# Residual input load into x2 moved from the sync queue to the gpsimd queue as zero fill plus accumulating DMA

A Trainium2 kernel in raw Bass, reviewed for correctness before it was run.

## The reference

~~~python
import math
import jax, jax.numpy as jnp
from jax import lax
import numpy as np
D_MODEL = 2048
BATCH = 1
SEQ = 256
DEPTH = 1
HEAD_DIM = 64
D_MIX = D_MODEL
N_MIX_HEADS = D_MIX // HEAD_DIM
N_CONV_GROUPS = N_MIX_HEADS // 4
N_FOX_HEADS = (N_MIX_HEADS - N_CONV_GROUPS) // 2
N_NSA_HEADS = N_MIX_HEADS - N_CONV_GROUPS - N_FOX_HEADS
NSA_GROUP = 4
N_NSA_KV = N_NSA_HEADS // NSA_GROUP
D_FOX = N_FOX_HEADS * HEAD_DIM
D_NSA = N_NSA_HEADS * HEAD_DIM
D_NSA_KV = N_NSA_KV * HEAD_DIM
D_CONV = N_CONV_GROUPS * HEAD_DIM
IN_SPLITS = (D_FOX, D_FOX, D_FOX, N_FOX_HEADS,
             D_NSA, D_NSA_KV, D_NSA_KV, D_NSA_KV, D_NSA_KV, D_NSA_KV, D_NSA_KV, 3 * N_NSA_HEADS,
             D_CONV, D_CONV)
D_IN = sum(IN_SPLITS)
D_FF = 4 * D_MODEL
Q_BLOCK = 128
CMP_LEN = 32
CMP_STRIDE = 16
SEL_LEN = 64
N_SEL = 16
WINDOW = 512
CONV_WIDTH = 31
N_BUCKETS = 32
MAX_DISTANCE = 128
EPS = 1e-6
NEG = -1e30
BIG = 1e9
kernel_name = "hybrid_fox_nsa_conformer_adaln_trunk"
def rms_norm(x, g):
    xf = x.astype(jnp.float32)
    y = xf * lax.rsqrt(jnp.mean(xf * xf, axis=-1, keepdims=True) + EPS)
    return (y * g.astype(jnp.float32)).astype(x.dtype)
def layer_norm(x, g, b):
    xf = x.astype(jnp.float32)
    mu = jnp.mean(xf, axis=-1, keepdims=True)
    var = jnp.mean(jnp.square(xf - mu), axis=-1, keepdims=True)
    y = (xf - mu) * lax.rsqrt(var + EPS) * g.astype(jnp.float32) + b.astype(jnp.float32)
    return y.astype(x.dtype)
def masked_softmax(s, mask):
    p = jax.nn.softmax(jnp.where(mask, s, NEG), axis=-1)
    return jnp.where(mask, p, 0.0)
def t5_bucket(dist):
    n = jnp.maximum(dist, 0)
    max_exact = N_BUCKETS // 2
    nf = jnp.maximum(n, 1).astype(jnp.float32)
    large = max_exact + (jnp.log(nf / max_exact) / math.log(MAX_DISTANCE / max_exact)
                         * (N_BUCKETS - max_exact)).astype(jnp.int32)
    large = jnp.minimum(large, N_BUCKETS - 1)
    return jnp.where(n < max_exact, n, large)
def qk_bias(table, dist):
    q_len, k_len = dist.shape
    b = table[t5_bucket(dist)]
    return b.reshape(q_len, k_len, N_NSA_KV, NSA_GROUP).transpose(2, 3, 0, 1)
def fox_attention(q, k, v, log_f):
    B, S, H, Dh = q.shape
    scale = Dh ** -0.5
    Fh = jnp.cumsum(log_f, axis=1).transpose(0, 2, 1)
    kpos = jnp.arange(S)
    def block(i):
        t0 = i * Q_BLOCK
        qpos = t0 + jnp.arange(Q_BLOCK)
        qb = lax.dynamic_slice_in_dim(q, t0, Q_BLOCK, axis=1)
        Fq = lax.dynamic_slice_in_dim(Fh, t0, Q_BLOCK, axis=2)
        s = jnp.einsum('bqhd,bkhd->bhqk', qb, k, preferred_element_type=jnp.float32) * scale
        s = s + Fq[..., :, None] - Fh[..., None, :]
        p = masked_softmax(s, kpos[None, :] <= qpos[:, None])
        return jnp.einsum('bhqk,bkhd->bqhd', p.astype(v.dtype), v)
    out = lax.map(block, jnp.arange(S // Q_BLOCK))
    return out.transpose(1, 0, 2, 3, 4).reshape(B, S, H * Dh)
def nsa_attention(q, kc, vc, ks, vs, kw, vw, gates, w_cmp_k, w_cmp_v, pos_cmp, rel_bias):
    B, S, H, Dh = q.shape
    G, R = N_NSA_KV, NSA_GROUP
    scale = Dh ** -0.5
    n_cmp = (S - CMP_LEN) // CMP_STRIDE + 1
    n_sel = S // SEL_LEN
    n_top = min(N_SEL, n_sel)
    T = n_top * SEL_LEN
    cidx = jnp.arange(n_cmp)[:, None] * CMP_STRIDE + jnp.arange(CMP_LEN)[None, :]
    cmp_end = cidx[:, -1]
    pos = pos_cmp[None, None, :, None, :]
    k_cmp = jnp.einsum('bnlgd,lde->bnge', kc[:, cidx] + pos, w_cmp_k)
    v_cmp = jnp.einsum('bnlgd,lde->bnge', vc[:, cidx] + pos, w_cmp_v)
    sel_start = jnp.arange(n_sel) * SEL_LEN
    overlap = ((cidx[:, 0][:, None] < sel_start[None, :] + SEL_LEN)
               & (cmp_end[:, None] >= sel_start[None, :])).astype(jnp.float32)
    ks_t = ks.transpose(0, 2, 1, 3)
    vs_t = vs.transpose(0, 2, 1, 3)
    pad = ((0, 0), (WINDOW, 0), (0, 0), (0, 0))
    kw_pad = jnp.pad(kw, pad)
    vw_pad = jnp.pad(vw, pad)
    table = rel_bias.astype(jnp.float32)
    tbl_g = table.reshape(N_BUCKETS, G, R).transpose(1, 0, 2)
    gates = gates.reshape(B, S, H, 3)
    gather = jax.vmap(jax.vmap(lambda a, ix: a[ix]))
    lookup = jax.vmap(lambda tb, bk: tb[bk], in_axes=(0, 1), out_axes=1)
    j = jnp.arange(n_sel)
    def block(i):
        t0 = i * Q_BLOCK
        qpos = t0 + jnp.arange(Q_BLOCK)
        qg = lax.dynamic_slice_in_dim(q, t0, Q_BLOCK, axis=1).reshape(B, Q_BLOCK, G, R, Dh)
        gb = lax.dynamic_slice_in_dim(gates, t0, Q_BLOCK, axis=1).reshape(B, Q_BLOCK, G, R, 3)
        s_c = jnp.einsum('bqgrd,bngd->bgrqn', qg, k_cmp, preferred_element_type=jnp.float32) * scale
        s_c = s_c + qk_bias(table, qpos[:, None] - cmp_end[None, :])
        p_c = masked_softmax(s_c, cmp_end[None, :] <= qpos[:, None])
        o_c = jnp.einsum('bgrqn,bngd->bqgrd', p_c.astype(v_cmp.dtype), v_cmp)
        imp = jnp.einsum('bgrqn,nj->bgqj', p_c, overlap)
        cur = qpos // SEL_LEN
        forced = (j[None, :] == 0) | (j[None, :] == cur[:, None]) | (j[None, :] == cur[:, None] - 1)
        valid = sel_start[None, :] <= qpos[:, None]
        imp = jnp.where(forced, BIG, jnp.where(valid, imp, NEG))
        _, top = lax.top_k(imp, n_top)
        tok = (top[..., None] * SEL_LEN + jnp.arange(SEL_LEN)).reshape(B, G, Q_BLOCK, T)
        flat = tok.reshape(B, G, Q_BLOCK * T)
        k_sel = gather(ks_t, flat).reshape(B, G, Q_BLOCK, T, Dh)
        v_sel = gather(vs_t, flat).reshape(B, G, Q_BLOCK, T, Dh)
        b_sel = lookup(tbl_g, t5_bucket(qpos[None, None, :, None] - tok))
        s_s = jnp.einsum('bqgrd,bgqtd->bgrqt', qg, k_sel, preferred_element_type=jnp.float32) * scale
        s_s = s_s + b_sel.transpose(0, 1, 4, 2, 3)
        p_s = masked_softmax(s_s, (tok <= qpos[None, None, :, None])[:, :, None])
        o_s = jnp.einsum('bgrqt,bgqtd->bqgrd', p_s.astype(v_sel.dtype), v_sel)
        kwb = lax.dynamic_slice_in_dim(kw_pad, t0, WINDOW + Q_BLOCK, axis=1)
        vwb = lax.dynamic_slice_in_dim(vw_pad, t0, WINDOW + Q_BLOCK, axis=1)
        kpos = t0 - WINDOW + jnp.arange(WINDOW + Q_BLOCK)
        dist = qpos[:, None] - kpos[None, :]
        s_w = jnp.einsum('bqgrd,bkgd->bgrqk', qg, kwb, preferred_element_type=jnp.float32) * scale
        s_w = s_w + qk_bias(table, dist)
        p_w = masked_softmax(s_w, (dist >= 0) & (dist < WINDOW) & (kpos[None, :] >= 0))
        o_w = jnp.einsum('bgrqk,bkgd->bqgrd', p_w.astype(vwb.dtype), vwb)
        g = jax.nn.sigmoid(gb.astype(jnp.float32))
        out = g[..., 0:1] * o_c + g[..., 1:2] * o_s + g[..., 2:3] * o_w
        return out.astype(q.dtype)
    out = lax.map(block, jnp.arange(S // Q_BLOCK))
    return out.transpose(1, 0, 2, 3, 4, 5).reshape(B, S, H * Dh)
def conformer_conv(a, gate, w_dw, b_dw, ln_g, ln_b):
    u = a * jax.nn.sigmoid(gate)
    y = lax.conv_general_dilated(u, w_dw[:, None, :], window_strides=(1,),
                                 padding=[(CONV_WIDTH - 1, 0)],
                                 dimension_numbers=('NWC', 'WIO', 'NWC'),
                                 feature_group_count=u.shape[-1])
    y = layer_norm(y + b_dw, ln_g, ln_b)
    return jax.nn.silu(y)
def split_in(z):
    pts = np.cumsum(np.array(IN_SPLITS))[:-1].tolist()
    return jnp.split(z, pts, axis=-1)
def setup_inputs(seed: int = 0) -> dict:
    key = jax.random.key(seed)
    ks = jax.random.split(key, 24)
    n = jax.random.normal
    f32 = jnp.float32
    L, Dh = CMP_LEN, HEAD_DIM
    return {
        "x": n(ks[0], (BATCH, SEQ, D_MODEL), f32),
        "c": n(ks[1], (BATCH, D_MODEL), f32),
        "w_mod": n(ks[2], (DEPTH, D_MODEL, 6 * D_MODEL), f32) * (0.5 * D_MODEL ** -0.5),
        "b_mod": n(ks[3], (DEPTH, 6 * D_MODEL), f32) * 0.02,
        "norm1_g": 1.0 + 0.05 * n(ks[4], (DEPTH, D_MODEL), f32),
        "w_in": n(ks[5], (DEPTH, D_MODEL, D_IN), f32) * D_MODEL ** -0.5,
        "b_f": jax.random.uniform(ks[6], (DEPTH, N_FOX_HEADS), f32, 3.0, 6.0),
        "w_cmp_k": n(ks[7], (DEPTH, L, Dh, Dh), f32) * (L * Dh) ** -0.5,
        "w_cmp_v": n(ks[8], (DEPTH, L, Dh, Dh), f32) * (L * Dh) ** -0.5,
        "pos_cmp": n(ks[9], (DEPTH, L, Dh), f32) * 0.5,
        "conv_w": n(ks[10], (DEPTH, CONV_WIDTH, D_CONV), f32) * CONV_WIDTH ** -0.5,
        "conv_b": n(ks[11], (DEPTH, D_CONV), f32) * 0.02,
        "conv_ln_g": 1.0 + 0.05 * n(ks[12], (DEPTH, D_CONV), f32),
        "conv_ln_b": n(ks[13], (DEPTH, D_CONV), f32) * 0.02,
        "w_out": n(ks[14], (DEPTH, D_MIX, D_MODEL), f32) * D_MIX ** -0.5,
        "norm2_g": 1.0 + 0.05 * n(ks[15], (DEPTH, D_MODEL), f32),
        "w_mlp1": n(ks[16], (DEPTH, D_MODEL, D_FF), f32) * D_MODEL ** -0.5,
        "w_mlp2": n(ks[17], (DEPTH, D_FF, D_MODEL), f32) * D_FF ** -0.5,
        "rel_bias": n(ks[18], (N_BUCKETS, N_NSA_HEADS), f32) * 0.5,
        "final_g": 1.0 + 0.05 * n(ks[19], (D_MODEL,), f32),
    }
def reference(x, c, w_mod, b_mod, norm1_g, w_in, b_f, w_cmp_k, w_cmp_v, pos_cmp,
              conv_w, conv_b, conv_ln_g, conv_ln_b, w_out, norm2_g, w_mlp1, w_mlp2,
              rel_bias, final_g):
    B, S, _ = x.shape
    c_act = jax.nn.silu(c)
    for l in range(DEPTH):
        mod = (c_act @ w_mod[l] + b_mod[l])[:, None, :]
        sh1, sc1, g1, sh2, sc2, g2 = jnp.split(mod, 6, axis=-1)
        h = rms_norm(x, norm1_g[l]) * (1.0 + sc1) + sh1
        (fq, fk, fv, ff, nq, kc, vc, ksl, vsl, kwn, vwn, ng, ca, cg) = split_in(h @ w_in[l])
        hd = lambda t: t.reshape(B, S, -1, HEAD_DIM)
        log_f = jax.nn.log_sigmoid(ff.astype(jnp.float32) + b_f[l].astype(jnp.float32))
        o_fox = fox_attention(hd(fq), hd(fk), hd(fv), log_f)
        o_nsa = nsa_attention(hd(nq), hd(kc), hd(vc), hd(ksl), hd(vsl), hd(kwn), hd(vwn), ng,
                              w_cmp_k[l], w_cmp_v[l], pos_cmp[l], rel_bias)
        o_conv = conformer_conv(ca, cg, conv_w[l], conv_b[l], conv_ln_g[l], conv_ln_b[l])
        mixed = jnp.concatenate([o_fox, o_nsa, o_conv], axis=-1)
        x = x + g1 * (mixed @ w_out[l])
        h = rms_norm(x, norm2_g[l]) * (1.0 + sc2) + sh2
        x = x + g2 * (jnp.square(jax.nn.relu(h @ w_mlp1[l])) @ w_mlp2[l])
    return rms_norm(x, final_g)
_drawn_inputs = setup_inputs
def setup_inputs(seed=0):
    import zlib
    import numpy as np
    out = dict(_drawn_inputs(seed))
    spreads = {}
    factors = {'norm1_g': 6.885,
     'b_f': 4.004,
     'conv_b': 29.718,
     'conv_ln_g': 24.863,
     'conv_ln_b': 62.929,
     'rel_bias': 2.702,
     'norm2_g': 4.973,
     'pos_cmp': 3.029}
    for name, (base, spread) in spreads.items():
        noise = np.random.default_rng([zlib.crc32(name.encode()), seed]).standard_normal(out[name].shape)
        drawn = base * np.exp(spread * noise) if base else spread * noise
        out[name] = __import__('jax').numpy.asarray(drawn.astype(out[name].dtype))
    for name, factor in factors.items():
        out[name] = (out[name] * factor).astype(out[name].dtype)
    return out
~~~

## The kernel before

This version passed the check below.

Parts that the change does not touch are left out, as marked.

~~~python
import math
from contextlib import ExitStack
import numpy as np
import concourse.bass as bass
from concourse import mybir
P = 128
D = 2048
S = 256
TT = S // P
KT = D // P
FF = 4 * D
HD = 64
NFOX = 12
NNSA = 12
NKV = 3
NCMP = 15
NCMP0 = 7
CMP_STRIDE = 16
CMP_LEN = 32
CONV_W = 31
CT = 4
D_CONV = CT * P
GW = 512
TAIL = 176
NB = 32
NEG = -1e30
SCALE = 8.0
EPS = 1e-6
QUARTERS = 4
HALVES = 8
N_IN = 11
FCOLS = NFOX * HD
COL_G = NFOX
COL_V = COL_G + 3 * NNSA
NCOLS = 2 * GW + TAIL - FCOLS
CA, CG, FV, FE, NQ, NS, NC, FA, FB, FC, TL = range(N_IN)
STRAIGHT = (FV, FE, TL)
OPEN_LONG = {FA: 3, FB: 0, FC: 1, TL: 2}
OPEN_LATE = {CA: 3, CG: 0, FV: 1, FE: 2}
UNITS = [(g, 0, 1, g % 4, True, g not in OPEN_LONG) for g in range(N_IN)]
# ... lines 41 to 45 left out
N_UNITS = len(UNITS)
COPIED = [u for u, (g, q, n, _, _, closed) in enumerate(UNITS) if closed and q + n < 4]
ADDED = [u for u, (g, q, n, _, _, closed) in enumerate(UNITS) if closed and q + n == 4]
BEFORE = [max((w for w in range(u) if UNITS[w][3] == UNITS[u][3]), default=None) for u in range(N_UNITS)]
IN_QUARTERS = [(g, q) for g, first, n, *_ in UNITS for q in range(first, first + n)]
N_IN_Q = len(IN_QUARTERS)
FIRST_HALF = [2 * sum(unit[2] for unit in UNITS[:u]) for u in range(N_UNITS + 1)]
HALF_AT = [(u, j) for u, unit in enumerate(UNITS) for j in range(2 * unit[2])]
IN_HALVES = 2 * N_IN_Q
FIRST_GROUPS = 4
HALF_AT[0:8] = [(n % 4, n // 4) for n in range(8)]
UNIT_END = [5 + u if u < 4 else FIRST_HALF[u + 1] for u in range(N_UNITS)]
# ... lines 58 to 60 left out
G_OUT = N_IN
G_MLP = G_OUT + 4
N_GROUPS = G_MLP + 8 * QUARTERS
BPAD = 384
ARENA = 68 * 1024 + 512
AT_XN = 47 * 1024 - 512
VECTOR_TAPS = [18, 22, 26]
SCALAR_TAPS = [tap for tap in range(CONV_W) if tap not in VECTOR_TAPS]
SUMS = 4 + 8
TAP_HALF = FIRST_HALF[ADDED[1] + 1] + 6
FOX_AT = 72
FOX_STEPS = NFOX + 1
NSA_STEPS = 2 * NNSA + 1
OUT_HALVES = 32
OUT_ITEMS = [(2, 0), (2, 1), (2, 2), (3, 0), (3, 1), (3, 2), (0, 0), (0, 1), (0, 2), (1, 0), (1, 1), (1, 2), (0, 6),
# ... lines 76 to 79 left out
OUT_PAIR = (1, 0, 2, 3)
EARLY_PAIR = (None, None, 1, 0)
OUT_END = [last_half(i, range(8)) for i in range(4)]
EARLY_END = [last_half(i, range(3)) for i in range(4)]
LAST_OUT = IN_HALVES + OUT_HALVES - 1
BY_TILE = 4
RAW_B = (1, 2, 3)
PRE_ITEMS = 4
NSA_ITEM = dict(zip([0, 2, 3, 4, 6, 7, 8, 10, 11, 12, 14, 15, 16, 18, 20, 22], range(PRE_ITEMS, 20)))
SLOTS = [(n, n - FOX_AT if FOX_AT <= n < FOX_AT + FOX_STEPS else None) for n in range(IN_HALVES)]
SLOTS += [(IN_HALVES + n, None) for n in range(PRE_ITEMS)]
NSA_SLOT = len(SLOTS)
SLOTS += [(IN_HALVES + NSA_ITEM[t] if t in NSA_ITEM else None, FOX_STEPS + t) for t in range(NSA_STEPS)]
TAIL_SLOT = len(SLOTS)
SLOTS += [(IN_HALVES + n, None) for n in range(PRE_ITEMS + len(NSA_ITEM), OUT_HALVES)]
AHEAD = 3
def next_half(half):
    return half + AHEAD if half is not None and half + AHEAD < IN_HALVES + OUT_HALVES else None
TURNS = [(n, None) for n in range(AHEAD)] + [(next_half(half), step) for half, step in SLOTS]
NSA_TURN = NSA_SLOT + AHEAD
TAIL_TURN = TAIL_SLOT + AHEAD
LF_TURN = FIRST_HALF[UNITS.index((FE, 3, 1, 2, False, True)) + 1] + 4
F_SLOT = 64
MIX_SLOTS = [FOX_AT + 6, FOX_AT + 10, FOX_AT + 14, NSA_SLOT + 14, NSA_SLOT + 17, TAIL_SLOT + 1]
GATE_SLOTS = [NSA_SLOT + t for t in (18, 19, 20, 21)]
MIX_TURNS = [n + AHEAD for n in MIX_SLOTS]
GATE_TURNS = [n + AHEAD for n in GATE_SLOTS]
RESIDUAL_TURNS = [TAIL_TURN + t for t in (4, 5, 8)]
EARLY_TURNS = [NSA_TURN - 1, NSA_TURN + 3]
EARLY_GATE_TURNS = [TAIL_TURN + t for t in (0, 1)]
EARLY_SUM_TURNS = [TAIL_TURN + t for t in (2, 3)]
SQUARE_TURNS = [TAIL_TURN + t for t in (6, 7)]
X2_TURN = TAIL_TURN + 1
CMP_TURNS = [NSA_TURN + t for t in (13, 15, 22)]
# ... lines 114 to 124 left out
MOD_FIRST = 8
# ... lines 126 to 128 left out
MODS_AT = {turn: 1 + (turn in (9, 21, 27, 33)) for turn in range(5, 60, 2) if turn != 45}
# ... lines 130 to 132 left out
MOD_LATE = 64
MOD_SLOT = {m: m % 4 for m in range(8, 20)} | {m: (m - 20) % 3 for m in range(20, 28)}
MOD_SLOT |= {m: m % 2 for m in range(28, MOD_LATE + 2)}
MOD_USES = {m: sum(MOD_SLOT[n] == MOD_SLOT[m] for n in range(MOD_FIRST, m + 1)) for m in MOD_SLOT}
MOD_NEXT = {m: next((n for n in MOD_SLOT if n > m and MOD_SLOT[n] == MOD_SLOT[m]), None) for m in MOD_SLOT}
SMALL_TURN = 44
LATE_AHEAD = 1
LATE_MODS = (4, 5, 6, 7, 9, 11, 12, 14, 15, 17, 18, 20, 21, 23, 24)
LATE_SLOTS = 6
LATE_LOADS = {3: 2, 4: 1, 5: 1, 7: 1, 9: 1, 11: 1, 12: 1, 14: 1, 15: 1}
# ... lines 143 to 145 left out
FIRST_UP = [(i, j) for j in range(4) for i in (0, 1, 3)] + [(2, j) for j in range(4)]
FIRST_UP += [(i, j) for j in range(4, 8) for i in range(4)]
UP_PAIR = (0, 1, 2, 3)
END_ORDER = (4, 5, 6, 7, 0, 1, 2, 3)
LATE_SCALE = {6: (8, 2, MOD_LATE + 4), 12: (10, 2, MOD_LATE + 8), 18: (12, 2, MOD_LATE + 12), 24: (14, 2, MOD_G2)}
LATE_H = {13: 4, 17: 5, 21: 6, 26: 7}
# ... lines 152 to 154 left out
H_AT = {12: 2, 20: 3, 27: 4, 33: 5, 39: 6, 45: 7}
def view(ap, dims, shift=0):
    return bass.AP(ap.tensor, ap.offset + shift, [list(ap.ap[0])] + [list(d) for d in dims])
def build(nc, x_d, c_d, wmod_d, bcol_d, bmod_d, n1_d, n2_d, fg_d, main_d, tail_d, bf_d, wck_d, wcv_d, pos_d,
          convw_d, convb_d, lng_d, lnb_d, rel_d, onehot_d, out_d):
    f32, f32r = mybir.dt.float32, mybir.dt.float32r
    ALU, ACT, AX = mybir.AluOpType, mybir.ActivationFunctionType, mybir.AxisListType
    bias_scratch = nc.dram_tensor("bias_scratch", (NNSA, BPAD), f32, kind="Internal").ap()
    ctx = ExitStack()
    with ctx:
        def sb(name, shape, dt=f32, where=ctx):
            return where.enter_context(nc.sbuf_tensor(name, shape, dt))
        def sem(name):
            return ctx.enter_context(nc.semaphore(name))
# ... lines 169 to 221 left out
        K = 1024
# ... lines 223 to 262 left out
        s_cmp = at("s_cmp", AT_XN + 3 * K, [P, TT, NNSA, 16])
        x2 = at("x2", 16 * K, [P, TT, D])
        xn2 = at("xn2", 48 * K, [P, TT, D])
        late = at("late", 48 * K, [P, 2, D])
# ... lines 267 to 280 left out
        quad = [ctx.enter_context(nc.psum_tensor(f"quad{i}", [P, 4 * GW], f32)) for i in range(2)]
# ... lines 282 to 338 left out
        dve_c = sem("dve_c")
        pool_c = sem("pool_c")
        bias_ps = sem("bias_ps")
        bias_row = sem("bias_row")
# ... lines 343 to 348 left out
        conv_fin = sem("conv_fin")
        early_ok = sem("early_ok")
        conv_ready = sem("conv_ready")
        mc_hi = sem("mc_hi")
        ln_ps = sem("ln_ps")
        ln_root = sem("ln_root")
        ln_sig = sem("ln_sig")
        ln_sq = sem("ln_sq")
        ln_var = sem("ln_var")
        ln_y = sem("ln_y")
        lf_in = sem("lf_in")
        lf_exp = sem("lf_exp")
        gate_ok = sem("gate_ok")
        lf_ok = sem("lf_ok")
        f_ps = sem("f_ps")
        f_sb = sem("f_sb")
        s_ready = sem("s_ready")
        s_biased = sem("s_biased")
        p_ready = sem("p_ready")
        t_ready = sem("t_ready")
        t_act = sem("t_act")
        o_ready = sem("o_ready")
        o_used = sem("o_used")
        swap_ok = sem("swap_ok")
        cmp_x = sem("cmp_x")
        cmp_copy = sem("cmp_copy")
        zeros = sem("zeros")
        cmp_ps = sem("cmp_ps")
        cmp_sb = sem("cmp_sb")
        cmp_exp = sem("cmp_exp")
        mix_mul = sem("mix_mul")
        mix_done = sem("mix_done")
        mt_ps = sem("mt_ps")
        mt_hi = sem("mt_hi")
        h_hi = sem("h_hi")
        u_step = sem("u_step")
        up_used = sem("up_used")
        up_square = sem("up_square")
        up_copy = sem("up_copy")
        u_cast = sem("u_cast")
        x2_in = sem("x2_in")
        x2_sum = sem("x2_sum")
        fg_in = sem("fg_in")
        y_gain = sem("y_gain")
        y_ok = sem("y_ok")
        y_ok_act = sem("y_ok_act")
        y_out_s = sem("y_out_s")
        N_SMALL = 7
        def block_half(tensor, j, width):
            return tensor[(j // 2) % 4][:, (j % 2) * 2 * width:(j % 2 + 1) * 2 * width]
        def results_of(g, bank):
            by_feature = bank[:, :].rearrange("p (k t) -> p k t", k=4)
            if g == CA:
                return [(conv_in[:, :, CONV_W - 1:], by_feature)]
            if g == CG:
                return [(conv_y[:, :, :], by_feature)]
            by_token = bank[:, :].rearrange("p (t n) -> p t n", t=TT)
            if g == FV:
                return [(val_f[:, :, 0:GW], by_token)]
            if g == FE:
                return [(val_f[:, :, GW:FCOLS], by_token[:, :, 0:FCOLS - GW]),
                        (val_n[:, :, 0:2 * GW - FCOLS], by_token[:, :, FCOLS - GW:GW])]
            if g == TL:
                return [(val_n[:, :, 2 * GW - FCOLS:NCOLS], by_token[:, :, 0:TAIL])]
            at = 4 * (FA, FB, FC, NQ, NS, NC).index(g)
            return [(z_t[:, at:at + 4, :], by_feature)]
        def mod_buffer(m):
            slot = MOD_SLOT[m]
            if slot < 2:
                return mod_raw[slot], mod_full[slot], 16 * MOD_USES[m]
            return early_raw[slot - 2], early_full[slot - 2], 16 * MOD_USES[m]
        def late_buffer(j):
            slot, uses = j % LATE_SLOTS, j // LATE_SLOTS + 1
            if slot < 2:
                return mod_raw[slot], mod_full[slot], 16 * (MOD_USES[MOD_LATE - 2] + uses)
            return late_raw[slot - 2], late_full[slot - 2], 16 * uses
        NORM_FIRST, NORM_LATE = slice(0, 2 * P), slice(D // 2, D)
        def late_tile(b):
            at = (b - KT // 4) % 2 * 2 * S
            return late[:, (b - KT // 4) // 2, at:at + 2 * S]
        def end_half(n):
            return slice(3 * GW + n * (GW // 2), 3 * GW + (n + 1) * (GW // 2))
        DVE_PARTS = ((0, GW), (2 * GW, 3 * GW + P * 2))
        ACT_PARTS = ((GW, 2 * GW), (3 * GW + P * 2, D))
        block = ctx.enter_context(nc.Block())
        @block.sync
        def _(sp):
            def weights(g, q):
                sp.wait_ge(lo_done, (g - 1) * 8 + 2 * q + 2)
                sp.dma_start(raw[q][:, :], main_d[g * 4 + q, :, :]).then_inc(raw_full[q], 16)
            def modulation(m, slot):
                sp.wait_ge(mod_step, m)
                sp.dma_start(mod_raw[slot][:, :], wmod_d[m, :, :]).then_inc(mod_full[slot], 16)
            def late_modulation(j):
                if j >= LATE_SLOTS:
                    sp.wait_ge(mod_step, MOD_LATE + j - LATE_SLOTS + 2)
                dst, full, _ = late_buffer(j)
                sp.dma_start(dst[:, :], wmod_d[MOD_LATE + j, :, :]).then_inc(full, 16)
            sp.dma_start(c_col[:, :], c_d).then_inc(c_in, 16)
            def first_modulation(m):
                sp.dma_start(first_raw[m][:, :], wmod_d[m, :, :]).then_inc(first_in[m], 16)
            for tt in range(TT):
                sp.dma_start(x_a[:, tt, :], x_d[tt * P:(tt + 1) * P, :]).then_inc(x_in[tt], 16)
                first_modulation(tt)
            sp.dma_start(n1[:, :], n1_d).then_inc(col_in, 16)
            sp.dma_start(b_col[:, :], bcol_d).then_inc(col_in, 16)
            def early_modulation(m, steps):
                sp.wait_ge(mod_step, steps)
                dst, full, _ = mod_buffer(m)
                sp.dma_start(dst[:, :], wmod_d[m, :, :]).then_inc(full, 16)
            def first_block(n):
                sp.dma_start(raw[n][:, :], main_d[n, :, :]).then_inc(raw_full[n], 16)
            for m in range(2, 4):
                first_modulation(m)
            sp.dma_start(rel_t[:, :], rel_d).then_inc(rel_in, 16)
            sp.dma_start(onehot[:, :], onehot_d).then_inc(rel_in, 16)
            first_block(0)
            first_block(1)
            for m in range(4, 7):
                first_modulation(m)
            sp.wait_ge(mod_step, 4)
            first_modulation(7)
            first_block(2)
            first_block(3)
            def small_loads():
                loads = [(n2[:, :], n2_d),
                         (bf_b[:, :], bf_d.to_broadcast([P, NFOX])), (convw[:, :, :], convw_d),
                         (convb[:, :], convb_d), (lng[:, :], lng_d), (lnb[:, :], lnb_d),
                         (pos_t[:, :], pos_d)]
                assert len(loads) == N_SMALL
                for dst, src in loads:
                    sp.dma_start(dst, src).then_inc(small_in, 16)
            def next_quarter(r):
                sp.wait_ge(lo_done, 2 * (r - 4) + 2)
                g, q = IN_QUARTERS[r] if r < N_IN_Q else (None, None)
                if g == TL:
                    sp.dma_start(raw[r % 4][:, 0:4 * TAIL], tail_d[q, :, :]).then_inc(raw_full[r % 4], 16)
                else:
                    sp.dma_start(raw[r % 4][:, :], main_d[r, :, :]).then_inc(raw_full[r % 4], 16)
            for n in range(2):
                early_modulation(MOD_FIRST + n, n + 2)
            m = MOD_FIRST
            for turn, (half, _) in enumerate(TURNS):
                if half is not None and half % 2:
                    next_quarter(half // 2 + 4)
                if turn in (1, 3):
                    early_modulation(10 + turn // 2, 8 - turn // 2)
                for _ in range(MODS_AT.get(turn, 0)):
                    if MOD_NEXT[m] is not None:
                        early_modulation(MOD_NEXT[m], m + 2)
                    m += 1
                if turn == SMALL_TURN:
                    small_loads()
                if turn == X2_TURN:
                    sp.wait_ge(mt_ps, 6)
                    for tt in range(TT):
                        sp.dma_start(x2[:, tt, :], x_d[tt * P:(tt + 1) * P, :]).then_inc(x2_in, 16)
                    late_modulation(3)
                if turn == NSA_TURN + 12:
                    sp.wait_ge(pe_half, max(EARLY_END[2:] + [last_half(i, range(3)) for i in range(2)]))
                    late_modulation(2)
            sp.wait_ge(x2_sum, 3)
            sp.wait_ge(pe_half, IN_HALVES + OUT_HALVES - 3)
            late_modulation(4)
            late_modulation(5)
            m = MOD_LATE + LATE_SLOTS
            def mlp_loads(q):
                for i in range(8):
                    for r in range(4):
                        weights(q * 8 + (G_MLP + i), r)
                        if i < 4 and r == 1:
                            modulation(q * 4 + (5 * KT + i), i % 2)
            for n in range(8 * HALVES):
                if n % 2 and n // 2 + 4 < 4 * HALVES:
                    weights(G_MLP + n // 8 + 1, n // 2 % 4)
                for _ in range(LATE_LOADS.get(n, 0)):
                    late_modulation(m - MOD_LATE)
                    m += 1
                if n in (25, 26) + G2_ROW_AT[0:2]:
                    modulation(m, m % 2)
                    m += 1
            sp.wait_ge(evac_dve, 4)
            sp.dma_start(acc[1][:, :], fg_d.to_broadcast([P, D])).then_inc(fg_in, 16)
            with sp.Fori(1, QUARTERS) as q:
                mlp_loads(q)
            for tt in range(TT):
                for n in range(2):
                    for parts, done in ((DVE_PARTS, y_ok), (ACT_PARTS, y_ok_act)):
                        sp.wait_ge(done, 2 * tt + n + 1)
                        cols = slice(*parts[n])
                        sp.dma_start(out_d[tt * P:(tt + 1) * P, cols], y_out[tt][:, cols]).then_inc(y_out_s, 16)
            sp.wait_ge(y_out_s, 8 * 16)
        @block.gpsimd
        def _(pool):
            n = 0
            def step(ins):
                nonlocal n
                ins.then_inc(pool_c, 1)
                n += 1
                pool.wait_ge(pool_c, n)
            step(nc.gpsimd.memset(ident[:, :], 0.0))
            step(nc.gpsimd.affine_select(out=ident[:, :], in_=ident[:, :], compare_op=ALU.not_equal, fill=1.0,
                                         base=0, pattern=[[-1, P]], channel_multiplier=1))
            step(nc.gpsimd.memset(ones[:, :], 1.0))
            step(nc.gpsimd.memset(ones_conv[:, :], 1.0 / D_CONV))
            step(nc.gpsimd.memset(tri[:, :], 1.0))
            step(nc.gpsimd.affine_select(out=tri[:, :], in_=tri[:, :], compare_op=ALU.is_ge, fill=0.0,
                                         base=0, pattern=[[1, P]], channel_multiplier=-1))
            step(nc.gpsimd.memset(causal[:, :], 0.0))
            step(nc.gpsimd.affine_select(out=causal[:, :], in_=causal[:, :], compare_op=ALU.is_ge, fill=NEG,
                                         base=P, pattern=[[-1, S]], channel_multiplier=1))
            step(nc.gpsimd.memset(neg_id[:, :], 0.0))
            for base in (0, HD // 2, HD, HD + HD // 2):
                step(nc.gpsimd.affine_select(out=neg_id[:, :], in_=neg_id[:, :], compare_op=ALU.not_equal,
                                             fill=-SCALE, base=-base, pattern=[[-1, NFOX]], channel_multiplier=1))
            step(nc.gpsimd.memset(seen[:, :], 1.0))
            step(nc.gpsimd.affine_select(out=seen[:, :], in_=seen[:, :], compare_op=ALU.is_ge, fill=0.0,
                                         base=-(CMP_LEN - 1), pattern=[[0, 1]], channel_multiplier=1))
            nc.gpsimd.memset(bias_p[:, :], NEG).then_inc(consts, 1)
            def compressed_zeros():
                pool.wait_ge(pe_half, IN_HALVES)
                pool.wait_ge(mt_ps, 3)
                for dst, value in ((k_cmp[:, :, :], 0.0), (v_cmp_t[:, :, :], 0.0), (v_cmp[:, :, :], 0.0),
                                   (s_cmp[:, :, :, :], NEG), (p_cmp[:, :, :, 16:32], 0.0)):
                    nc.gpsimd.memset(dst, value).then_inc(zeros, 1)
            for s in range(2):
                if s:
                    compressed_zeros()
                a = acc[1 - s]
                pool.wait_ge(mod_step, (1, MOD_G2 + 1)[s])
                nc.gpsimd.memset(a[:, :], 0.0).then_inc(acc_zero, 1)
                pool.wait_ge(acc_zero, s + 1)
                pool.dma_start(a[0:1, :], bmod_d[s:s + 1, :]).then_inc(acc_init[s], 16)
        @block.scalar
        def _(act):
            A = nc.scalar.activation
            act.wait_ge(c_in, 16)
            A(c_tmp[:, :], c_col[:, :], ACT.Sigmoid).then_inc(c_sig, 1)
            def sqrt_table(n):
                act.wait_ge(c_sig, 1)
                A(table[:, n:n + 1], c_tmp[:, 0:1], ACT.Sqrt)
            sqrt_table(0)
            def first_squares(tt):
                act.wait_ge(x_in[tt], 16)
                for cg in range(4):
                    n = 4 * tt + cg
                    A(sq_a[:, n * GW // 2:(n + 1) * GW // 2].bitcast(mybir.dt.bfloat16),
                      x_a[:, tt, cg * GW:(cg + 1) * GW], ACT.Square, accum_out=ssq[:, 0, tt, cg:cg + 1])\
                        .then_inc(act_sq, 1)
            first_squares(0)
            for n in range(2):
                act.wait_ge(c_ps, n + 1)
                cols = slice(n * (D // 2), (n + 1) * (D // 2))
                A(acc[0][:, cols], quad[0][:, cols], ACT.Copy).then_inc(c_row, 1)
            first_squares(1)
            act.wait_ge(dve_ms, 1)
            A(root[:, :], mean_sq[:, :], ACT.Sqrt).then_inc(act_root, 1)
            def scale_x(half):
                act.wait_ge(rstd_ok, 1)
                cols = slice(half * (D // 2), (half + 1) * (D // 2))
                for tt in range(TT):
                    A(x_a[:, tt, cols], x_a[:, tt, cols], ACT.Copy, scale=rstd[:, tt:tt + 1]).then_inc(xn_ok, 1)
            def copy_x(b):
                act.wait_ge(xt_ps, b + 1)
                A(xn_t[:, 2 * b:2 * b + 2, :], aux[b % 2][:, :].rearrange("p (k t) -> p k t", k=2),
                  ACT.Copy).then_inc(xt_ok, 1)
            def weight_hi(g, j, width=GW, end=False):
                act.wait_ge(raw_full[j // 2], (g + 1) * 16)
                dst = end_hi[j - 4] if end else w_hi[j % 4]
                if not end and not (isinstance(g, int) and g == 0 and j < 4):
                    act.wait_ge(pe_half, g * 8 + j - 3)
                A(dst[:, 0:2 * width], block_half(raw, j, width), ACT.Copy).then_inc(hi_done, 1)
            def weight_hi_in(n):
                weight_hi(n // 8, n % 8, TAIL if n < IN_HALVES and UNITS[HALF_AT[n][0]][0] == TL else GW)
            def scale_shift(b):
                act.wait_ge(col_ok, b + 1)
                act.wait_ge(xt_ok, b + 1)
                if b >= 2:
                    act.wait_ge(h_ready, b - 1)
                for k in (2 * b, 2 * b + 1):
                    A(h_f[b % 2][:, (k % 2) * S:(k % 2 + 1) * S], xn_t[:, k, :], ACT.Identity,
                      bias=m_sum[:, 2 * k:2 * k + 1], scale=scale_h[:, k:k + 1]).then_inc(h_ok, 1)
                act.wait_ge(h_ok, 2 * b + 2)
                A(act_hi[:, 2 * b:2 * b + 2, :], h_f[b % 2][:, :].rearrange("p (k t) -> p k t", k=2), ACT.Copy)\
                    .then_inc(h_hi, 1)
            def bias_rows():
                act.wait_ge(consts, 1)
                act.wait_ge(bias_ps, 1)
                A(bias_p[:, P - 1:P - 1 + S], aux[3][0:NNSA, 0:S], ACT.Copy, scale=SCALE).then_inc(bias_row, 1)
                act.wait_ge(bias_row, 1)
                act.dma_start(bias_scratch[:, :], bias_p[:, :]).then_inc(bias_out, 16)
            def copy_result(u):
                act.wait_ge(pe_half, UNIT_END[u])
                for dst, src in results_of(UNITS[u][0], pair[UNITS[u][3]]):
                    last = A(dst, src, ACT.Copy)
                last.then_inc(evac_act, 1)
            def conv_products(tap):
                if tap in SCALAR_TAPS:
                    i = SCALAR_TAPS.index(tap)
                    act.wait_ge(conv_sem, SCALAR_TAPS[i - 2] + 1 if i > 2 else 1)
                    for ct in range(CT):
                        dst = conv_y[:, ct, :] if tap == 0 else conv_p[i % 2][:, ct, :]
                        last = A(dst, conv_in[:, ct, tap:tap + S], ACT.Copy if tap else ACT.Identity,
                                 scale=convw[:, ct, tap:tap + 1], bias=0.0 if tap else convb[:, ct:ct + 1])
                    last.then_inc(conv_tap, 1)
            scale_x(0)
            copy_x(0)
            copy_x(1)
            weight_hi_in(0)
            scale_shift(0)
            weight_hi_in(1)
            weight_hi_in(2)
            copy_x(2)
            copy_x(3)
            scale_x(1)
            weight_hi_in(3)
            for b in range(4, KT // 2):
                copy_x(b)
            bias_rows()
            def exp_scores(a):
                act.wait_ge(s_biased, a + 1)
                for tt, (at, n) in enumerate(((0, P), (P, S))):
                    last = A(score[a % 2][:, at:at + n], score[a % 2][:, at:at + n], ACT.Exp, scale=-1.0,
                             bias=neg_max[:, 2 * a + tt:2 * a + tt + 1],
                             accum_out=row_sum[:, 2 * a + tt:2 * a + tt + 1])
                last.then_inc(p_ready, 1)
            def copy_transposes(a):
                act.wait_ge(t_ready, a + 1)
                if a >= 2:
                    act.wait_ge(o_ready, a - 1)
                A(prob_t[a % 2][:, :], head_bank[a % 2][:, 0:3 * P], ACT.Copy).then_inc(t_act, 1)
            def mix_hi(n):
                act.wait_ge(mt_ps, n + 1)
                dst = fox_hi[:, 2 * n:2 * n + 2, :] if n < 3 else nsa_hi[:, 2 * n - 6:2 * n - 4, :]
                A(dst, spare[:, :].rearrange("p (k t) -> p k t", k=2), ACT.Copy).then_inc(mt_hi, 1)
            def gate_piece(cg):
                act.wait_ge(pe_mod, cg + 1)
                A(acc[1][:, cg * GW:(cg + 1) * GW], spare[:, :], ACT.Copy).then_inc(gate_row, 1)
            def squares(n, cg, sums, junk):
                act.wait_ge(x2_sum, sums)
                for tt in range(TT):
                    A(junk[tt][:, cg * GW:(cg + 1) * GW], x2[:, tt, cg * GW:(cg + 1) * GW], ACT.Square,
                      accum_out=ssq[:, n, tt, cg:cg + 1]).then_inc(act_sq, 1)
            junk = [xn2[:, tt, :] for tt in range(TT)]
            def last_squares(tt):
                if tt:
                    act.wait_ge(x2_sum, 4)
                else:
                    act.wait_ge(last_sum, 1)
                cols = slice(3 * GW, 4 * GW)
                A(junk[tt][:, cols], x2[:, tt, cols], ACT.Square, accum_out=ssq[:, 1, tt, 3:4]).then_inc(pass_sq, 1)
                act.wait_ge(dve_ms, 2 + tt)
                A(root[:, tt:tt + 1], mean_sq[:, tt:tt + 1], ACT.Sqrt).then_inc(act_root, 1)
            def first_rows(tt):
                act.wait_ge(b0_ps, tt + 1)
                act.wait_ge(col_ok, KT // 2 + 1)
                for k in range(2):
                    A(act_hi[:, k, tt * P:(tt + 1) * P], aux[0][:, k * S + tt * P:k * S + (tt + 1) * P], ACT.Identity,
                      bias=m_sum[:, 2 * KT + 2 * k:2 * KT + 2 * k + 1], scale=scale_h[:, k:k + 1]).then_inc(first_hi, 1)
                for k in range(2):
                    A(h2_f[0][:, k * S + tt * P:k * S + (tt + 1) * P], aux[0][:, k * S + tt * P:k * S + (tt + 1) * P],
                      ACT.Identity, bias=m_sum[:, 2 * KT + 2 * k:2 * KT + 2 * k + 1], scale=scale_h[:, k:k + 1])\
                        .then_inc(h_ok if tt else first_hf, 1)
            for turn, (half, step) in enumerate(TURNS):
                if turn < FIRST_GROUPS:
                    continue
                if turn == FIRST_GROUPS + 1:
                    scale_shift(1)
                for u in COPIED:
                    if turn == UNIT_END[u] + 3:
                        if u == COPIED[0]:
                            act.wait_ge(bias_out, 16)
                        copy_result(u)
                if turn == TAP_HALF - 1:
                    act.wait_ge(small_in, 16 * N_SMALL)
                    act.wait_ge(evac_add, added(CG))
                    A(conv_y[:, :, :], conv_y[:, :, :], ACT.Sigmoid).then_inc(conv_sig, 1)
                if turn in H_AT:
                    scale_shift(H_AT[turn])
                if half is not None:
                    weight_hi_in(half)
                if step is not None:
                    scored, transposed, _ = pairs(step)
                    if scored is not None:
                        exp_scores(scored)
                        exp_scores(scored + 1)
                    if transposed is not None:
                        copy_transposes(transposed)
                        copy_transposes(transposed + 1)
# ... lines 738 to 803 left out
            A(rstd_b[:, :], pair[1][:, 0:S], ACT.Copy).then_inc(rb_ok, 1)
            A(xn2[:, 1, NORM_LATE], x2[:, 1, NORM_LATE], ACT.Copy, scale=rstd[:, 1:2]).then_inc(xn_act, 1)
            def scale_shift2(b, source):
                if b >= 2:
# ... lines 808 to 875 left out
            for tt in range(TT):
                for n in range(2):
                    cols = end_half(n)
                    act.wait_ge(end_sum, 2 * tt + n + 1)
                    A(mod_raw[tt][:, cols], x2[:, tt, cols], ACT.Square, accum_out=ssq_end[:, tt, n:n + 1])\
                        .then_inc(end_sq, 1)
                act.wait_ge(dve_ms, 4 + tt)
# ... lines 883 to 889 left out
        def _(pe):
# ... lines 891 to 972 left out
            def rows(a, banks):
                for cg in range(4):
                    last = mm(banks[cg], ones[:, :], acc[a][:, cg * GW:(cg + 1) * GW], start=True, stop=True)
                last.then_inc(pe_mod, 1)
            pe.wait_ge(pool_c, 2)
            pe.wait_ge(mod_step, 1)
            for k in range(KT):
# ... lines 980 to 1084 left out
            def mix_transposes(n):
# ... lines 1086 to 1091 left out
                for kk in range(2):
                    for tt in range(TT):
                        last = nc.tensor.transpose(spare[:, kk * S + tt * P:kk * S + (tt + 1) * P],
                                                   source[:, tt, kk * P:(kk + 1) * P], ident[:, :])
                last.then_inc(mt_ps, 1)
            def conv_sums(source):
                for ct in range(CT):
# ... lines 1099 to 1120 left out
            def raw_transposes(b):
# ... lines 1122 to 1124 left out
                for kk in range(2):
                    for tt in range(TT):
                        k = 2 * b + kk
                        last = nc.tensor.transpose(aux[b][:, kk * S + tt * P:kk * S + (tt + 1) * P],
                                                   x2[:, tt, k * P:(k + 1) * P], ident[:, :])
                last.then_inc(raw_ps, 1)
            def rstd_rows():
# ... lines 1132 to 1326 left out
        def _(dve):
# ... lines 1328 to 1499 left out
            def out_residual(i):
                dve.wait_ge(pe_half, OUT_END[i])
                if i == 0:
                    dve.wait_ge(x2_in, 16 * TT)
                    dve.wait_ge(gate_row, 4)
                cols = slice(i * GW, (i + 1) * GW)
                gated(bank3[OUT_PAIR[i]], acc[1], cols, i)
                dve.wait_ge(evac_dve, i + 1)
                TTn(x2[:, :, cols], x2[:, :, cols], upd3, ALU.add).then_inc(x2_sum, 1)
            def last_residual(tt):
                cols = slice(3 * GW, 4 * GW)
# ... lines 1511 to 1515 left out
                else:
                    dve.wait_ge(out_tile, 1)
                    dve.wait_ge(x2_sum, 3)
                    link(TTn(upd3[:, 0, :], bank[:, 0, :], acc[1][:, cols], ALU.mult))
                TTn(x2[:, tt, cols], x2[:, tt, cols], upd3[:, tt, :], ALU.add)\
                    .then_inc(x2_sum if tt else last_sum, 1)
            def early_mean(n, count):
# ... lines 1523 to 1533 left out
            def first_norm(tt):
# ... lines 1535 to 1538 left out
                newton_step(tt, 2 + tt)
                TS(xn2[:, tt, NORM_FIRST], x2[:, tt, NORM_FIRST], rstd[:, at], None, ALU.mult).then_inc(xn_first, 1)
            def first_lo(tt):
                if tt:
# ... lines 1543 to 1562 left out
            def early_residual(i):
                cols = slice(i * GW, (i + 1) * GW)
                dve.wait_ge(x2_in, 16 * TT)
                link(TTn(x2[:, :, cols], x2[:, :, cols], early3(i), ALU.add))
            def gated(bank3, row, cols, done):
                gate3 = view(row[:, cols], [[0, TT], [1, GW]])
# ... lines 1569 to 1728 left out
            for b in RAW_B:
                raw_scaled(b)
            TS(xn2[:, 0, NORM_LATE], x2[:, 0, NORM_LATE], rstd[:, 0:1], None, ALU.mult).then_inc(xn_ok, 1)
            def first_square(i):
                tiles = slice(4 * i, 4 * i + 4)
# ... lines 1734 to 1760 left out
            def gate_y():
                dve.wait_ge(gate_row, 8)
                dve.wait_ge(evac_dve, 4 + 4 * (QUARTERS - 1))
                for cg in range(4):
                    cols = slice(cg * GW, (cg + 1) * GW)
                    link(TTn(y[:, :, cols], y[:, :, cols], view(acc[0][:, cols], [[0, TT], [1, GW]]), ALU.mult))
                    TTn(x2[:, :, cols], x2[:, :, cols], y[:, :, cols], ALU.add).then_inc(x2_sum, 1)
                    yield
            def down_last(cg):
# ... lines 1770 to 1773 left out
                dve.wait_ge(evac_dve, done)
                TTn(x2[:, :, cols], x2[:, :, cols], upd3, ALU.add).then_inc(x2_sum, 1)
                dve.wait_ge(x2_sum, 8 + cg + 1)
                TTn(y[:, :, cols], x2[:, :, cols], view(acc[1][:, cols], [[0, TT], [1, GW]]), ALU.mult)\
                    .then_inc(y_gain, 1)
            def mlp_quarter(q, final=False):
# ... lines 1780 to 1830 left out
            def last_rows(tt):
                dve.wait_ge(end_tile, tt + 1)
                dve.wait_ge(x2_sum, SUMS - 1)
                for n in range(2):
                    cols, bank = end_half(n), slice(n * (GW // 2), (n + 1) * (GW // 2))
                    link(TTn(upd3[:, tt, bank], bank3[3][:, tt, bank], acc[0][:, cols], ALU.mult))
                    TTn(x2[:, tt, cols], x2[:, tt, cols], upd3[:, tt, bank], ALU.add).then_inc(end_sum, 1)
                cols = slice(3 * GW, 4 * GW)
                dve.wait_ge(end_sum, 2 * tt + 2)
                TTn(y[:, tt, cols], x2[:, tt, cols], acc[1][:, cols], ALU.mult).then_inc(y_gain, 1)
            def last_rms(tt):
                at = slice(tt, tt + 1)
# ... lines 1843 to 1869 left out
def kernel(x, c, w_mod, b_mod, norm1_g, w_in, b_f, w_cmp_k, w_cmp_v, pos_cmp, conv_w, conv_b, conv_ln_g,
# ... lines 1871 to 1929 left out
    for name, a in host.items():
        a = np.ascontiguousarray(a)
        arrays[f"in_{name}"] = a
        args.append(nc.dram_tensor(f"in_{name}", a.shape, mybir.dt.from_np(a.dtype), kind="ExternalInput").ap())
    out = nc.dram_tensor("out", (S, D), mybir.dt.float32, kind="ExternalOutput").ap()
# ... lines 1935 to 1941 left out
~~~

## The change

The residual copy of `x` is now brought into `x2` by the gpsimd engine rather than the sync engine, which frees the sync queue for weight and modulation loads around `X2_TURN`. Gpsimd waits until the last mix transpose has released the arena bytes under `x2`. It then clears `x2` and adds the two token tiles of `x_d` with accumulating DMAs. Consumers still wait on `x2_in` as before.

~~~diff
--- before.py
+++ after.py
@@ -500,10 +500,8 @@
                 if turn == SMALL_TURN:
                     small_loads()
                 if turn == X2_TURN:
                     sp.wait_ge(mt_ps, 6)
-                    for tt in range(TT):
-                        sp.dma_start(x2[:, tt, :], x_d[tt * P:(tt + 1) * P, :]).then_inc(x2_in, 16)
                     late_modulation(3)
                 if turn == NSA_TURN + 12:
                     sp.wait_ge(pe_half, max(EARLY_END[2:] + [last_half(i, range(3)) for i in range(2)]))
                     late_modulation(2)
@@ -578,8 +576,15 @@
                 pool.wait_ge(mod_step, (1, MOD_G2 + 1)[s])
                 nc.gpsimd.memset(a[:, :], 0.0).then_inc(acc_zero, 1)
                 pool.wait_ge(acc_zero, s + 1)
                 pool.dma_start(a[0:1, :], bmod_d[s:s + 1, :]).then_inc(acc_init[s], 16)
+                if s == 0:
+                    pool.wait_ge(mt_ps, 6)
+                    nc.gpsimd.memset(x2[:, :, :], 0.0).then_inc(pool_c, 1)
+                    pool.wait_ge(pool_c, n + 1)
+                    for tt in range(TT):
+                        pool.dma_start(x2[:, tt, :], x_d[tt * P:(tt + 1) * P, :], accum_op=mybir.AluOpType.add)\
+                            .then_inc(x2_in, 16)
         @block.scalar
         def _(act):
             A = nc.scalar.activation
             act.wait_ge(c_in, 16)
~~~

## The check

The check is the build for the chip, then a run in the instruction-level simulator with its race detector on. The run must end, and the outputs must be finite and agree with the reference within bounds. The ways it can end:

A. it passes
B. a data race: two accesses to the same memory (SBUF, PSUM or DRAM) that nothing orders, a PSUM bank conflict among them
C. a semaphore race: a wait that different increments can meet, or an increment or clear that is not ordered with a wait and can change what the wait sees
D. deadlock or hang: instructions wait on each other for ever, whether the build finds the cycle, the simulator stops, or the run times out
E. NaN or inf turns up in an output or on the way
F. wrong values: finite, but they differ from the reference by more than the check allows
G. a read of memory that was never written or still holds another tile's data, or an access out of bounds
H. the build refuses the kernel: no space, an operand or instruction that the hardware rules do not allow, or a check of the builder such as low-precision accumulation
I. the chip stops the program with an error

## The review, before the run

**Position in the gpsimd stream (least trusted).** The new code sits in the `s == 0` pass of `for s in range(2)`. That pass runs early: its first wait is `mod_step >= 1`. The next item in the same in-order stream is now `pool.wait_ge(mt_ps, 6)`. Only after it, in the `s == 1` pass, does `compressed_zeros()` run.

`mt_ps` rises by one per `mix_transposes(n)`. There are six, at `MIX_SLOTS = [FOX_AT + 6, FOX_AT + 10, FOX_AT + 14, NSA_SLOT + 14, NSA_SLOT + 17, TAIL_SLOT + 1]`. `mix_hi` shows the split: `fox_hi` for `n < 3`, `nsa_hi` otherwise. The 12 FoX heads of 64 make 768 columns, or three pairs of 128-wide tiles, and the 12 NSA heads make three more. So `mt_ps >= 6` means all NSA output has been mixed and transposed.

NSA output includes the compressed branch, which uses `k_cmp`, `v_cmp_t`, `v_cmp`, `s_cmp` and `p_cmp`. Those five buffers are filled by `compressed_zeros()`, each memset ending in `.then_inc(zeros, 1)`. The code that waits on `zeros` is among the omitted lines. It must exist, since real data is written over and read beside those fills and the earlier version passed the race detector. The old waits agree: `compressed_zeros` needs only `pe_half >= IN_HALVES` and `mt_ps >= 3`, so it was meant to run between the FoX and NSA transposes.

Trace with numbers:
- Pool finishes the `acc[1]` initialisation and blocks on `mt_ps >= 6` with `mt_ps` at 0.
- The input projection and FoX proceed, and `mt_ps` reaches 3.
- Previously Pool would now raise `zeros` to 5. It is still blocked, so `zeros` stays at 0.
- The compressed branch waits for `zeros`, so the NSA mix cannot finish and `mix_transposes(3..5)` cannot all run.
- `mt_ps` never reaches 6. Sync also stops at `sp.wait_ge(mt_ps, 6)` on `X2_TURN`.

The cycle is Pool `mt_ps` wait → PE NSA transposes → NSA mix → compressed branch → `zeros` → Pool. No other engine issues those memsets, so nothing breaks it. The old sync-queue wait on `mt_ps >= 6` was safe because sync did not own the zero fills.

**Semaphore counts.** There are 15 `step` calls before the loop: two for `ident`, two for ones, two for `tri`, two for `causal`, five for `neg_id`, two for `seen`. So `n` is 15 and the new wait is for `pool_c` 16, which the new memset supplies. Nothing later on Pool uses `pool_c`. `x2_in` gets 2 × 16 = 32, matching `dve.wait_ge(x2_in, 16 * TT)`. Safe.

**Arena reuse.** `x2` is `[P, 2, 2048]` fp32 at 16 KiB, so it covers 16–32 KiB per partition. The guard `mt_ps >= 6` is the one the old load used, so the memset would stand behind the same six mix transposes as the old DMA. Safe if it were reached.

**Memset against accumulate.** The accumulate reads its destination. The wait on the memset's own completion comes before either DMA, so the zeros have landed. The two DMAs write disjoint `tt` slices, so no two accumulates share bytes. Safe.

**Legality.** The Trainium skill's page "DMA: Bandwidth & Descriptors" ties accumulation during DMA to the software path on GpSimd, which is where it is issued. Both sides are fp32 with equal shapes. No build refusal is expected.

**Numerics.** 0 + x in fp32 equals x, so values would be unchanged.

**Second pass.** `acc_init[1]` would also be held back behind the new wait, but the run stops earlier.

Chances: A 2%, B 2%, C 1%, D 92%, E 0.5%, F 0.5%, G 0.5%, H 1%, I 0.5%.

Forecast: D

## The result

The version deadlocked.

~~~text
DeadlockException: Deadlock detected!
simulate(): machine quiescent with 30 timeline(s) still parked — deadlock:
  core 0 I-10875: parked on DeviceAcquire { device: Engine { engine: Activation, component: WAIT_STAGE }, role: OTHER, parts: DeviceParts { mask: 65535, mode: 0 } }
  core 0 I-1646: parked on SemWait { wait: SyncWait { sync_type: semaphore, id: 131, ant_name: Some("pe_half"), wait_mode: sem_ge_imm, wait_value: Some(95), wait_reg: None }, receive_overhead_ns: 8 }
  core 0 I-1648: parked on DeviceAcquire { device: Engine { engine: Activation, component: WAIT_STAGE }, role: OTHER, parts: DeviceParts { mask: 65535, mode: 0 } }
  core 0 I-1649: parked on DeviceAcquire { device: Engine { engine: Activation, component: WAIT_STAGE }, role: OTHER, parts: DeviceParts { mask: 65535, mode: 0 } }
  core 0 I-1651: parked on DeviceAcquire { device: Engine { engine: Activation, component: WAIT_STAGE }, role: OTHER, parts: DeviceParts { mask: 65535, mode: 0 } }
  core 0 I-1652: parked on DeviceAcquire { device: Engine { engine: Activation, component: WAIT_STAGE }, role: OTHER, parts: DeviceParts { mask: 65535, mode: 0 } }
  core 0 I-1654: parked on DeviceAcquire { device: Engine { engine: Activation, component: WAIT_STAGE }, role: OTHER, parts: DeviceParts { mask: 65535, mode: 0 } }
  core 0 I-1656: parked on DeviceAcquire { device: Engine { engine: Activation, component: WAIT_STAGE }, role: OTHER, parts: DeviceParts { mask: 65535, mode: 0 } }
  core 0 I-331: parked on SemWait { wait: SyncWait { sync_type: semaphore, id: 130, ant_name: Some("lo_done"), wait_mode: sem_ge_imm, wait_value: Some(98), wait_reg: None }, receive_overhead_ns: 0 }
  core 0 I-5209: parked on DeviceAcquire { device: Engine { engine: PE, component: WAIT_STAGE }, role: OTHER, parts: DeviceParts { mask: 65535, mode: 0 } }
  core 0 I-5209: parked on SemWait { wait: SyncWait { sync_type: semaphore, id: 209, ant_name: Some("cmp_sb"), wait_mode: sem_ge_imm, wait_value: Some(2), wait_reg: None }, receive_overhead_ns: 29 }
  core 0 I-5210: parked on DeviceAcquire { device: Engine { engine: PE, component: WAIT_STAGE }, role: OTHER, parts: DeviceParts { mask: 65535, mode: 0 } }
  core 0 I-5211: parked on DeviceAcquire { device: Engine { engine: PE, component: WAIT_STAGE }, role: OTHER, parts: DeviceParts { mask: 65535, mode: 0 } }
  core 0 I-5214: parked on DeviceAcquire { device: Engine { engine: PE, component: WAIT_STAGE }, role: OTHER, parts: DeviceParts { mask: 65535, mode: 0 } }
[cut]
~~~

## The repair

A later version passed the same check. Against the failing version:

~~~diff
--- before.py
+++ after.py
@@ -566,30 +566,29 @@
             def compressed_zeros():
                 pool.wait_ge(pe_half, IN_HALVES)
                 pool.wait_ge(mt_ps, 3)
                 for dst, value in ((k_cmp[:, :, :], 0.0), (v_cmp_t[:, :, :], 0.0), (v_cmp[:, :, :], 0.0),
                                    (s_cmp[:, :, :, :], NEG), (p_cmp[:, :, :, 16:32], 0.0)):
                     nc.gpsimd.memset(dst, value).then_inc(zeros, 1)
             for s in range(2):
                 if s:
                     compressed_zeros()
-                a = acc[1 - s]
-                pool.wait_ge(mod_step, (1, MOD_G2 + 1)[s])
-                nc.gpsimd.memset(a[:, :], 0.0).then_inc(acc_zero, 1)
-                pool.wait_ge(acc_zero, s + 1)
-                pool.dma_start(a[0:1, :], bmod_d[s:s + 1, :]).then_inc(acc_init[s], 16)
-                if s == 0:
                     pool.wait_ge(mt_ps, 6)
                     nc.gpsimd.memset(x2[:, :, :], 0.0).then_inc(pool_c, 1)
                     pool.wait_ge(pool_c, n + 1)
                     for tt in range(TT):
                         pool.dma_start(x2[:, tt, :], x_d[tt * P:(tt + 1) * P, :], accum_op=mybir.AluOpType.add)\
                             .then_inc(x2_in, 16)
+                a = acc[1 - s]
+                pool.wait_ge(mod_step, (1, MOD_G2 + 1)[s])
+                nc.gpsimd.memset(a[:, :], 0.0).then_inc(acc_zero, 1)
+                pool.wait_ge(acc_zero, s + 1)
+                pool.dma_start(a[0:1, :], bmod_d[s:s + 1, :]).then_inc(acc_init[s], 16)
         @block.scalar
         def _(act):
             A = nc.scalar.activation
             act.wait_ge(c_in, 16)
             A(c_tmp[:, :], c_col[:, :], ACT.Sigmoid).then_inc(c_sig, 1)
             def sqrt_table(n):
                 act.wait_ge(c_sig, 1)
                 A(table[:, n:n + 1], c_tmp[:, 0:1], ACT.Sqrt)
             sqrt_table(0)
~~~

## Which parts matter

Each of these was run through the same check:

- only the part of the repair at lines 575 to 580 (from `a = acc[1 - s]`) of the failing version: deadlocked, as before
- only the part of the repair at lines 587 to 587 (from `@block.scalar`) of the failing version: deadlocked, as before

## Why

**The fault.** The change puts these lines in the `s == 0` pass of the Pool loop:

`if s == 0:`
`pool.wait_ge(mt_ps, 6)`

Pool runs its stream in order. In code order it initialises `acc[1]`, then waits for `mt_ps` 6, then fills and loads `x2`. Only after that, in the `s == 1` pass, does it call `compressed_zeros()`. That function itself needs only `pe_half` at `IN_HALVES` and `mt_ps` at 3.

**The cycle.**
- The holder: `mt_ps` gains one per `mix_transposes(n)`, and `MIX_SLOTS` has six entries. `mix_hi` sends `n < 3` to `fox_hi` and the rest to `nsa_hi`. So 3 can be reached without NSA, and 6 needs the NSA mix.
- The waiter: the NSA mix needs the compressed branch, which uses `k_cmp`, `v_cmp_t`, `v_cmp`, `s_cmp` and `p_cmp`. Pool fills those five and signals `zeros`.
- Pool stands at its wait for 6, ahead of those fills, so `zeros` stays at 0 and 6 never comes.

**The message.** An instruction in the PE wait stage is parked on `cmp_sb` 2, a semaphore of the compressed branch. That is a place where a missing `zeros` could stop PE.

The other printed entries read as backlog. The `pe_half` 95 wait matches `weight_hi` for half 98 (98 − 3), with seven other entries parked for the Activation wait stage. The `lo_done` 98 wait matches `next_quarter(52)`, since 2 × (52 − 4) + 2 = 98. Half 97 issues that call. With `IN_HALVES` at 88 (11 groups of 8 halves), this falls in a turn before `X2_TURN`. Sync therefore appears to have stopped short of its own `sp.wait_ge(mt_ps, 6)`.

**The repair.** It is one move, shown as two hunks. Deleting lines 575 to 580 removes the `acc` initialisation and the `if s == 0:` from above the `x2` block, which then falls under `if s:` after `compressed_zeros()`. The insertion before line 587 puts the `acc` initialisation back below it. Pool now signals `zeros` before it waits for 6, so the wait can be met. This cures the order and does not merely hide it.

Each half alone deadlocked:
- The first alone removes Pool's initialisation of `acc`, so nothing in the printed code raises `acc_init`. A stall on that is the likely cause.
- The second alone leaves the wait for 6 in the `s == 0` pass, ahead of the fills.

No line of the repair changes the memset, the accumulating DMAs, `pool_c` (15 steps, then 16) or `x2_in` (2 × 16 = 32). Since the repaired version passed with them, they are not at fault.

**Not settled.** The wait on `zeros` and the increment of `cmp_sb` are in omitted lines, and the printed tool text is cut before any entry for Pool. The link `zeros` → `cmp_sb` is inferred. Placing the `x2` block at the end of the `s == 1` pass, behind `mod_step` at `MOD_G2 + 1`, was not run.

## On a chip

The same wait order would hang a chip: Pool would wait for `mt_ps` 6 and nothing else in the printed code issues the fills, so the run would end in a timeout. This rests on the code and on the Trainium skill's page "Debugging Trainium Hangs", which names an unsatisfiable set of semaphore waits as one cause of kernel hangs; nothing here was run on a chip.

## The review in hindsight

The forecast was right. The step that decided it was placing the new wait in the Pool stream and seeing that "Only after it, in the `s == 1` pass, does `compressed_zeros()` run", then comparing the thresholds 3 and 6 of `mt_ps`. The `cmp_sb` wait in the tool text agrees with the compressed branch as the place where the work stops.

One side claim was wrong in all likelihood: "Sync also stops at `sp.wait_ge(mt_ps, 6)` on `X2_TURN`." The tool shows a `lo_done` 98 wait, which fits `next_quarter(52)` in an earlier turn. The loop over `TURNS` calls `next_quarter` for every odd half, and those loads depend on weight buffers being freed by engines already stalled. Counting halves up to `X2_TURN` would have suggested that sync cannot run that far ahead, though the increments of `lo_done` are in omitted lines. The claim did not bear on the outcome.

## What to carry to other kernels

When a load moves to another engine's queue, carry its waits over as well, and list everything that stands behind them in that in-order stream. For each later item, ask whether the awaited count depends on it. Here the same wait for `mt_ps` 6 passed on the sync queue, deadlocked on Pool ahead of the zero fills, and passed on Pool behind them.
